# A change to a kernel

A Trainium2 kernel in Tile for eight cores. Each change is traced through the code before it is run; then its result is given, and at the end why.

## The inputs

From the reference program:

~~~python
D_MODEL = 1024
BATCH = 1
SEQ = 2048
DEPTH = 1
N_MIXERS = 3
NORM_EPS = 1e-6
NEG_INF = -1e30
RWKV_HEAD_DIM = 64
RWKV_HEADS = D_MODEL // RWKV_HEAD_DIM
DECAY_LORA = 64
ICLR_LORA = 64
VALUE_LORA = 32
GATE_LORA = 128
RWKV_GN_EPS = 64e-5
N_RWKV_LAYERS = len(range(0, DEPTH, N_MIXERS))
N_VRES = N_RWKV_LAYERS - 1
NSA_HEADS = 16
NSA_KV_GROUPS = 2
NSA_HEAD_DIM = D_MODEL // NSA_HEADS
CMP_BLOCK = 32
CMP_STRIDE = 16
CMP_HIDDEN = 256
SLC_BLOCK = 64
SLC_TOPK = 16
WINDOW = 512
Q_BLOCK = 128
FORCE_BONUS = 1e4
NSA_IN_DIM = NSA_HEADS * NSA_HEAD_DIM + 6 * NSA_KV_GROUPS * NSA_HEAD_DIM + 3 * NSA_HEADS
N_NSA_LAYERS = len(range(1, DEPTH, N_MIXERS))
GLA_HEADS = 4
GLA_KEY_DIM = D_MODEL // 2
GLA_VAL_DIM = D_MODEL
GLA_GATE_LORA = 16
GLA_TAU = 16.0
GLA_CHUNK = 64
GLA_NORM_EPS = 1e-5
GLA_IN_DIM = 2 * GLA_KEY_DIM + 2 * GLA_VAL_DIM + GLA_GATE_LORA
N_GLA_LAYERS = len(range(2, DEPTH, N_MIXERS))
D_FF = 2816
FFN_CONV = 3
~~~

The reference program's inputs, by name, type and shape, before any split over the cores:

~~~text
x: bfloat16 [1, 2048, 1024]
norm_g: bfloat16 [1, 4, 1024]
ffn_w_in: bfloat16 [1, 1024, 5632]
ffn_conv_w: bfloat16 [1, 3, 2816]
ffn_conv_b: bfloat16 [1, 2816]
ffn_w_out: bfloat16 [1, 2816, 1024]
rwkv_mu: bfloat16 [1, 6, 1024]
rwkv_w_rkv: bfloat16 [1, 3, 1024, 1024]
rwkv_w0: bfloat16 [1, 1024]
rwkv_w1: bfloat16 [1, 1024, 64]
rwkv_w2: bfloat16 [1, 64, 1024]
rwkv_a0: bfloat16 [1, 1024]
rwkv_a1: bfloat16 [1, 1024, 64]
rwkv_a2: bfloat16 [1, 64, 1024]
rwkv_g1: bfloat16 [1, 1024, 128]
rwkv_g2: bfloat16 [1, 128, 1024]
rwkv_k_k: bfloat16 [1, 1024]
rwkv_k_a: bfloat16 [1, 1024]
rwkv_r_k: bfloat16 [1, 16, 64]
rwkv_ln_w: bfloat16 [1, 1024]
rwkv_ln_b: bfloat16 [1, 1024]
rwkv_w_o: bfloat16 [1, 1024, 1024]
rwkv_v0: bfloat16 [0, 1024]
rwkv_v1: bfloat16 [0, 1024, 32]
rwkv_v2: bfloat16 [0, 32, 1024]
nsa_w_in: bfloat16 [0, 1024, 1840]
nsa_cmp_w1: bfloat16 [0, 2, 2048, 256]
nsa_cmp_b1: bfloat16 [0, 2, 256]
nsa_cmp_w2: bfloat16 [0, 2, 256, 64]
nsa_cmp_pe: bfloat16 [0, 2, 32, 64]
nsa_w_o: bfloat16 [0, 1024, 1024]
gla_w_in: bfloat16 [0, 1024, 3088]
gla_a_up: bfloat16 [0, 16, 512]
gla_a_bias: bfloat16 [0, 512]
gla_norm_w: bfloat16 [0, 256]
gla_w_o: bfloat16 [0, 1024, 1024]
~~~

## The kernel

This version passes the check below. Parts that the changes do not touch are left out, as marked.

~~~python
import math
import numpy as np
import ml_dtypes
import concourse.bass as bass
from concourse import mybir
from concourse.kernels.custom_comms.mesh import tile_mesh_allgather_device, tile_mesh_alltoall_device
BF = mybir.dt.bfloat16
F32 = mybir.dt.float32
AF = mybir.ActivationFunctionType
OP = mybir.AluOpType
AX = mybir.AxisListType
GROUPS = [list(range(8))]
D = 1024
NF = 22
EPS = 1e-6
EM = math.exp(-0.5)
def input_shard_spec():
    return {}
def _consts():
    cols = {}
    mats = []
    pos = 0
    def add(name, m):
        nonlocal pos
        m = np.asarray(m, np.float32)
        assert m.shape[0] == 128
        cols[name] = (pos, pos + m.shape[1])
        pos += m.shape[1]
        mats.append(m)
# ... lines 30 to 67 left out
def kernel(tc, ins, outs):
    nc = tc.nc
    A, T = nc.scalar, nc.tensor
# ... lines 71 to 81 left out
    def fsz(ap):
        n = 1
        for d in ap.shape[1:]:
            n *= d
        return n
    def act(o, i, f, bias=0.0, scale=1.0, **kw):
        cost["act"] += 0.1 + fsz(o) / 1200.0 + (0.09 if not isinstance(scale, float) else 0)
        return A.activation(o, i, f, bias=bias, scale=scale, **kw)
    class Eng:
        def __init__(self, e, name, base, per):
            self.e, self.name, self.base, self.per = e, name, base, per
        def __getattr__(self, n):
            f = getattr(self.e, n)
            def g(o, *a, **kw):
                cost[self.name] += self.base + fsz(o) * self.per
                return f(o, *a, **kw)
            return g
    V = Eng(nc.vector, "dve", 0.08, 0.0009)
    P = Eng(nc.gpsimd, "pool", 0.1, 0.0018)
    def mm(o, l, r, start=True, stop=True):
        c = max(0.03, fsz(r) / 2100.0)
        if fsz(l) <= 64 and l.shape[0] <= 64:
            c *= 0.55
        cost["pe"] += c
        return T.matmul(o, l, r, start=start, stop=stop, skip_group_check=True)
    class Sched:
        def __init__(self):
            self.streams, self.done = [], {}
            self.t = 0.0
            self.free = {"act": 0.0, "dve": 0.0, "pool": 0.0}
        def add(self, name, prio, gen, deps=()):
            self.streams.append([prio, name, gen, tuple(deps), 0.0])
        def run(self):
            while self.streams:
                best = None
                for st in self.streams:
                    if any(d not in self.done for d in st[3]):
                        continue
                    rdy = max([st[4]] + [self.done[d] for d in st[3]])
                    late = max(0.0, rdy - self.t)
                    key = (0 if late <= 0.05 else late, st[0])
                    if best is None or key < best[0]:
                        best = (key, st, rdy)
                _, st, rdy = best
                for k in cost:
                    cost[k] = 0.0
                self.t = max(self.t, rdy)
                try:
                    lat = next(st[2]) or 0.0
                    fin = False
                except StopIteration:
                    lat, fin = 0.0, True
                self.t += cost["pe"]
                r = self.t + 0.2
                for k in self.free:
                    if cost[k]:
                        self.free[k] = max(self.free[k], r) + cost[k]
                        r = max(r, self.free[k])
                st[4] = r + 0.15 + lat
                if fin:
                    self.done[st[1]] = st[4]
                    self.streams.remove(st)
    with tc.sbuf_pool(name="keep", bufs=1) as keep:
        cst = keep.tile([128, cnp.shape[1]], BF, name="cst")
        C = {k: cst[:, a:b] for k, (a, b) in ccols.items()}
        i64 = C["xinit"][:, 0:64]
        xt = keep.tile([128, 2, D], BF, name="xt")
        xh = keep.tile([1, D], BF, name="xh", tag="kxh")
        rtab = keep.tile([128, 9], F32, name="rtab")
        prow = keep.tile([96, 128], BF, name="prow")
        crow = keep.tile([88, 128], BF, name="crow")
        par = keep.tile([128, 96], F32, name="par")
        cpar = keep.tile([128, 88], F32, name="cpar")
        kas = keep.tile([128, 2, 8], F32, name="kas")
        ha0 = keep.tile([128, 8], F32, name="ha0")
        wl = keep.tile([128, 8, 256], BF, name="wl", tag="kwl")
        w2 = keep.tile([65, D], BF, name="w2", tag="kw2")
        a2 = keep.tile([128, D], BF, name="a2", tag="ka2")
        g2 = keep.tile([128, D], BF, name="g2")
        rhrk = keep.tile([128, 8, 2], BF, name="rhrk")
        small = keep.tile([128, 64], F32, name="small")
        epsn = keep.tile([128, 4], F32, name="epsn")
        x = ins["x"]
        S = nc.sync
        S.dma_start(out=xt[:], in_=x[0, bass.ds(pid * 256, 256), :].rearrange("(t p) d -> p t d", p=128))
        S.dma_start(out=cst[:], in_=cdram[:, :])
        S.dma_start(out=prow[0:48], in_=ins["rwkv_mu"][0].rearrange("c (k p) -> (c k) p", p=128))
        S.dma_start(out=prow[80:88], in_=ins["norm_g"][0, 0].rearrange("(k p) -> k p", p=128))
        S.dma_start(out=xh[:], in_=x[0, bass.ds((pid * 256 + 2047) % 2048, 1), :])
        S.dma_start(out=rtab[:], in_=tdram[bass.ds(pid, 1), :, :].rearrange("o p f -> (o p) f"))
        for n, nm in ((48, "rwkv_k_k"), (56, "rwkv_k_a"), (64, "rwkv_a0")):
            S.dma_start(out=prow[n:n + 8], in_=ins[nm][0].rearrange("(k p) -> k p", p=128))
        S.dma_start(out=prow[72:80], in_=ins["rwkv_r_k"][0].rearrange("(k h) n -> k (h n)", h=2))
        S.dma_start(out=prow[88:96], in_=ins["norm_g"][0, 2].rearrange("(k p) -> k p", p=128))
        S.dma_start(out=wl[:, :, 0:64], in_=ins["rwkv_w1"][0].rearrange("(k p) n -> p k n", p=128))
        S.dma_start(out=wl[:, :, 64:128], in_=ins["rwkv_a1"][0].rearrange("(k p) n -> p k n", p=128))
        S.dma_start(out=wl[:, :, 128:256], in_=ins["rwkv_g1"][0].rearrange("(k p) n -> p k n", p=128))
        S.dma_start(out=w2[0:64], in_=ins["rwkv_w2"][0])
        S.dma_start(out=w2[64:65], in_=ins["rwkv_w0"][0:1, :])
        S.dma_start(out=a2[64:128], in_=ins["rwkv_a2"][0])
# ... lines 182 to 187 left out
        wrr = wpool.tile([128, 8, D], BF, name="wrr")
        wrk_ = wpool.tile([128, 8, D], BF, name="wrk_")
        wv = keep.tile([128, 8, D], BF, name="wv", tag="wvo")
# ... lines 191 to 195 left out
        S.dma_start(out=g2[:], in_=ins["rwkv_g2"][0])
        S.dma_start(out=crow[0:66], in_=ins["ffn_conv_w"][0].rearrange("s (f p) -> (s f) p", p=128))
        S.dma_start(out=crow[66:88], in_=ins["ffn_conv_b"][0].rearrange("(f p) -> f p", p=128))
        wos = ins["rwkv_w_o"][0].rearrange("(k p) n -> p k n", p=128)
        wis = ins["ffn_w_in"][0].rearrange("(k p) (j n) -> p k j n", p=128, j=2)
        p1ctx = tc.sbuf_pool(name="ph1", bufs=1)
        p1 = p1ctx.__enter__()
        psctx = tc.psum_pool(name="ps", bufs=2)
        ps = psctx.__enter__()
        def bank(tag, dt=F32):
            tag = "X" if tag == "X" else "bk"
            return ps.tile([128, 512 if dt == F32 else 1024], dt, name=tag, tag=tag, bufs=2 if tag == "X" else 6)
        b16 = p1.tile([128, 4, 2048], BF, name="b16", tag="b16")
        b12 = p1.tile([128, 6144], BF, name="b12", tag="b12")
# ... lines 210 to 217 left out
        xmv = p1.tile([128, 8, 256], BF, name="xmv", tag="Qq")
        xmr = p1.tile([128, 8, 256], BF, name="xmr")
        xmk = p1.tile([128, 8, 256], BF, name="xmk")
        V.memset(small[:], 1.0)
        act(small[0:1, 60:61], small[0:1, 61:62], AF.Exp)
        MU, KK, KA, A0, RK, G0, G2 = 0, 48, 56, 64, 72, 80, 88
        def mu(c, k=None):
            return par[:, MU + c * 8:MU + c * 8 + 8] if k is None else par[:, MU + c * 8 + k:MU + c * 8 + k + 1]
# ... lines 226 to 232 left out
        rh = p1.tile([1, 1], BF, name="rh")
        dg = p1.tile([128, 2, 128], BF, name="dg")
        pt = bank("sc", BF)
# ... lines 236 to 238 left out
            V.tensor_scalar(dg[:, t], C["ident"], small[:, 8 + t:9 + t], None, OP.mult)
# ... lines 240 to 273 left out
        def sw(ap, k8=True):
            return ap.rearrange("p k (t s n) -> p k t s n", t=2, s=2)
# ... lines 276 to 286 left out
        sched = Sched()
        hw = p1.tile([65, 256], BF, name="hw")
        haT = p1.tile([128, 256], BF, name="haT")
        sigw = p1.tile([128, 2, D], BF, name="sigw")
        tha = p1.tile([128, 8, 256], BF, name="tha")
        sg = p1.tile([128, 256], BF, name="sg")
        sgt = p1.tile([128, 256], BF, name="sgt")
# ... lines 294 to 309 left out
        def genLora():
            for t in range(2):
                for hf in range(2):
                    zp = bank("L")
                    mm(zp[:], hw[:, t * 128:t * 128 + 128], w2[:, hf * 512:hf * 512 + 512])
                    sl = sigw[:, t, hf * 512:hf * 512 + 512]
                    act(sl, zp[:], AF.Tanh, scale=0.5)
                    V.tensor_scalar(sl, sl, 0.5, 0.5, OP.mult, OP.add)
                    yield
            for p2 in range(4):
                zp = bank("inv")
                for i in range(2):
                    p = 2 * p2 + i
                    mm(zp[:, i * 256:i * 256 + 256], a2[64:128, p * 128:p * 128 + 128], haT[64:128])
                for i in range(2):
                    p = 2 * p2 + i
                    act(tha[:, p], zp[:, i * 256:i * 256 + 256], AF.Tanh, scale=0.5, bias=ha0[:, p:p + 1])
                yield
        pwctx = tc.sbuf_pool(name="pw", bufs=2, side="right")
        pw = pwctx.__enter__()
        KPS, KKB = {}, {}
        rsT = pw.tile([16, 256], BF, name="rsT", bufs=1)
        def newton(y, x, tmp):
            V.tensor_scalar(y.bitcast(mybir.dt.int32), x.bitcast(mybir.dt.int32), -0.5, 1597463007.0, OP.mult, OP.add)
            for _ in range(3):
                V.tensor_tensor(tmp, y, y, OP.mult)
                V.tensor_tensor(tmp, tmp, x, OP.mult)
                V.tensor_scalar(tmp, tmp, -0.5, 1.5, OP.mult, OP.add)
                V.tensor_tensor(y, y, tmp, OP.mult)
        def genK():
            ssb = ps.tile([128, 512], F32, name="X", tag="X", bufs=2)
            ssv = ssb[:, 0:32].rearrange("p (t h) -> p t h", t=2)
            sqs = {}
            def ssmm(p):
                for t in range(2):
                    mm(ssv[:, t, 2 * p:2 * p + 2], sqs[p][:, t * 128:t * 128 + 128], C["hones"])
            for p in range(8):
                kpj = bank("pj")
                for k in range(8):
                    mm(kpj[:, 0:256], wr[1][:, k, p * 128:p * 128 + 128], xmk[:, k], k == 0, k == 7)
                kkb = pw.tile([128, 256], BF, name="kkb", bufs=8)
                KKB[p] = kkb
                act(kkb[:], kpj[:, 0:256], AF.Identity, scale=par[:, KK + p:KK + p + 1])
                kf = pw.tile([128, 256], BF, name="kf", tag="kkn")
                P.tensor_scalar(kf[:], tha[:, p], kas[:, 0, p:p + 1], kas[:, 1, p:p + 1], OP.mult, OP.add)
                kp = pw.tile([128, 4, 64], BF, name="kp", bufs=8)
                KPS[p] = kp
                V.tensor_tensor(kp[:].rearrange("p c n -> p (c n)"), kpj[:, 0:256], kf[:], OP.mult)
                sq = pw.tile([128, 256], BF, name="sq", tag="sq")
                P.tensor_tensor(sq[:], kkb[:], kkb[:], OP.mult)
                sqs[p] = sq
                yield
                if p:
                    ssmm(p - 1)
            yield
            ssmm(7)
            nt = pw.tile([128, 3, 32], F32, name="nt", bufs=1)
            V.tensor_scalar(nt[:, 0], ssb[:, 0:32], 1e-24, None, OP.max)
            newton(nt[:, 1], nt[:, 0], nt[:, 2])
            rst = pw.tile([128, 2, 16], BF, name="rst", bufs=1)
            V.tensor_copy(rst[:].rearrange("p t h -> p (t h)"), nt[:, 1])
            yield
            tp = bank("sc", BF)
            for t in range(2):
                T.transpose(tp[0:16, t * 128:t * 128 + 128], rst[:, t], C["ident"])
            V.tensor_copy(rsT[:], tp[0:16, 0:256])
        vu = p1.tile([128, 2, D], BF, name="vu")
        HV = p1.tile([128, 4, 16, 64], BF, name="HV")
        vmean = p1.tile([128, 2, 16], F32, name="vmean")
# ... lines 379 to 395 left out
        lts = p1.tile([128, 8, 2, 4, 128], BF, name="lts", tag="b16")
        QX = p1.tile([128, 6144], BF, name="QX", tag="b12")
        Qt = QX[:, 0:2048].rearrange("p (q c n) -> p q c n", q=8, c=4)
        Xh = QX[:, 2048:5120].rearrange("p (q c n) -> p q c n", q=8, c=3)
        pay = p1.tile([128, 8, 128], BF, name="pay")
        PC = p1.tile([128, 8, 4], F32, name="PC")
        bon = p1.tile([128, 2, 16], F32, name="bon")
        AR, BKT, RH = {}, {}, {}
        def genA(p):
# ... lines 405 to 411 left out
            PR = pw.tile([128, 4, 65], BF, name="PR")
            PB = pw.tile([128, 4, 65], BF, name="PB")
# ... lines 414 to 416 left out
            rs = pw.tile([128, 4, 64], BF, name="rs")
# ... lines 418 to 420 left out
            kkn = pw.tile([128, 4, 64], BF, name="kkn", tag="kkn")
            V.tensor_tensor(kkn[:].rearrange("p c n -> p (c n)"), bcp[:, 0:256], KKB[p][:], OP.mult)
            na = pw.tile([128, 256], BF, name="na")
# ... lines 424 to 427 left out
            ar = pw.tile([128, 2, 4, 64], BF, name="ar", bufs=6)
            AR[p] = ar
            bk = pw.tile([128, 2, 4, 64], BF, name="bk")
            V.tensor_tensor(ar[:, 0], kkn[:], PR[:, :, 0:64], OP.mult)
            V.tensor_tensor(ar[:, 1], rs[:], PR[:, :, 1:65], OP.mult)
            def v4(ap):
                return ap.rearrange("p (t s) n -> p t s n", t=2)
# ... lines 435 to 438 left out
            rb = pw.tile([128, 256], BF, name="rb", tag="sq")
# ... lines 440 to 442 left out
            for h in range(2):
                L = bank("L")
# ... lines 445 to 458 left out
            bkt = pw.tile([128, 4, 128], BF, name="bkt", bufs=6)
# ... lines 460 to 473 left out
            rh0 = pw.tile([128, 2, 2, 128], BF, name="rh0", bufs=6)
            RH[p] = rh0
            act(rh0[:].rearrange("p t j n -> p (t j n)"), rp[:], AF.Copy)
        def units(g):
            for i in range(2):
                for h in range(2):
                    for t in range(2):
                        for e in range(2):
                            yield 2 * g + i, h, 2 * t + e, slice(e * 64, e * 64 + 64), (i * 2 + h) * 2 + t
        def genB(g):
            def ibank():
                b = bank("inv")
                return b, b[:].rearrange("p (u n) -> p u n", u=8)
            def bc(nm):
                return C[nm].unsqueeze(1).broadcast_to([128, 8, 64])
            Tn = pw.tile([128, 8, 64], BF, name="Tn", bufs=4)
            Tt = pw.tile([128, 8, 64], BF, name="Tt", bufs=4)
# ... lines 491 to 498 left out
            for lv in (2, 4, 8, 16, 32):
# ... lines 500 to 503 left out
                Ym = pw.tile([128, 8, 64], BF, name="Ym", bufs=2)
                V.tensor_tensor(Ym[:], bv, bc(f"m{lv}"), OP.mult)
                yield
                Tt2 = pw.tile([128, 8, 64], BF, name="Tt", bufs=4)
# ... lines 508 to 511 left out
                if lv != 32:
                    Tn2 = pw.tile([128, 8, 64], BF, name="Tn", bufs=4)
# ... lines 514 to 520 left out
            GS, NTS = {}, {}
            for i in range(2):
# ... lines 523 to 531 left out
                Gs = pw.tile([128, 2, 128], BF, name="Gs", bufs=4)
# ... lines 533 to 538 left out
            for i in range(2):
# ... lines 540 to 556 left out
                NT = pw.tile([128, 4, 64], BF, name="NT", bufs=4)
# ... lines 558 to 562 left out
            XV = {}
            for i in range(2):
                p = 2 * g + i
                Gs, bkt = GS[i], BKT[p]
                X = bank("X")
# ... lines 568 to 596 left out
        with tc.manual_schedule(engines={mybir.EngineType.PE, mybir.EngineType.Activation, mybir.EngineType.DVE, mybir.EngineType.Pool}):
# ... lines 598 to 606 left out
            sched.run()
        wo = keep.tile([128, 8, D], BF, name="wo", tag="wvo")
        for q in range(4):
            S.dma_start(out=wo[:, 2 * q:2 * q + 2, :], in_=wos[:, 2 * q:2 * q + 2, :])
        lnw = keep.tile([128, D], BF, name="lnw")
        lnb = keep.tile([128, D], BF, name="lnb", tag="kw2")
        rg1 = keep.tile([128, D], BF, name="rg1", tag="ka2")
        rg3 = keep.tile([128, D], BF, name="rg3", tag="kxh")
        S.dma_start(out=lnw[:], in_=ins["rwkv_ln_w"][0:1, :].broadcast_to([128, D]))
        S.dma_start(out=lnb[:], in_=ins["rwkv_ln_b"][0:1, :].broadcast_to([128, D]))
        S.dma_start(out=rg1[:], in_=ins["norm_g"][0, 1:2, :].broadcast_to([128, D]))
        S.dma_start(out=rg3[:], in_=ins["norm_g"][0, 3:4, :].broadcast_to([128, D]))
        pwctx.__exit__(None, None, None)
        w2pool_ctx.__exit__(None, None, None)
        wictx = tc.sbuf_pool(name="wi", bufs=1, side="right", reuse_waits="tile")
        wip = wictx.__enter__()
        FQ = [(0, 6), (6, 12), (12, 17), (17, 22)]
        wiq = []
        def load_wi(pool, q, gate=None):
            f0, f1 = FQ[q]
            n = (f1 - f0) * 128
            w = pool.tile([128, 8, 2, n], BF, name=f"wi{q}")
            wiq.append(w)
            if gate is not None:
                V.tensor_copy(w[0:1, 0:8:2, :, 0], gate.rearrange("o (a b) -> o a b", b=2))
            for k in range(0, 8, 2):
                for j in range(2):
                    S.dma_start(out=w[:, k:k + 2, j], in_=wis[:, k:k + 2, j, f0 * 128:f1 * 128])
        payin = p1.tile([128, 8, 128], BF, name="payin")
        tile_mesh_alltoall_device(tc, payin[:], pay[:], replica_groups=GROUPS)
        So = p1.tile([128, 8, 64], BF, name="So")
        V.memset(So[:, 0], 0.0)
        V.tensor_copy(So[:, 1], payin[:, 0, 64:128])
        for r in range(1, 7):
            sp = bank("sc")
            for h in range(2):
                hs = slice(h * 64, h * 64 + 64)
                mm(sp[hs, 0:64], payin[hs, r, 0:64], So[hs, r])
            V.tensor_tensor(So[:, r + 1], sp[:, 0:64], payin[:, r, 64:128], OP.add)
        Sin = p1.tile([128, 8, 64], BF, name="Sin")
        tile_mesh_alltoall_device(tc, Sin[:], So[:], replica_groups=GROUPS)
        Qq = p1.tile([128, 8, 4, 64], BF, name="Qq", tag="Qq")
        for p in range(8):
            qp = bank("sc")
            qv = qp[:, 0:192].rearrange("p (c n) -> p c n", c=3)
            for c in range(1, 4):
                for h in range(2):
                    hs = slice(h * 64, h * 64 + 64)
                    mm(qv[hs, c - 1], Xh[hs, p, c - 1, 0:64], Qt[hs, p, c])
            V.tensor_scalar(Qq[:, p, 1:4], qv, PC[:, p, 0:1], None, OP.mult)
            P.tensor_scalar(Qq[:, p, 0], Qt[:, p, 0], PC[:, p, 0:1], None, OP.mult)
        Gz = p1.tile([128, 2, D], BF, name="Gz", tag="xmr")
        Bz = p1.tile([128, 2, D], BF, name="Bz", tag="xmk")
        for t in range(2):
            V.tensor_tensor(Bz[:, t].rearrange("p (h n) -> p h n", h=16), vu[:, t].rearrange("p (h n) -> p h n", h=16),
                            bon[:, t].unsqueeze(2).broadcast_to([128, 16, 64]), OP.mult)
            V.tensor_tensor(Bz[:, t], Bz[:, t], lnb[:], OP.add)
            for hf in range(2):
                sl = slice(hf * 512, hf * 512 + 512)
                gp = bank("pj")
                mm(gp[:], sg[:, t * 128:t * 128 + 128], g2[:, sl])
                V.tensor_tensor(Gz[:, t, sl], gp[:], lnw[:, sl], OP.mult)
                V.tensor_tensor(Bz[:, t, sl], Bz[:, t, sl], gp[:], OP.mult)
        psctx.__exit__(None, None, None)
        yctx = tc.psum_pool(name="py", bufs=1, reuse_waits="tile")
        py = yctx.__enter__()
        psctx = tc.psum_pool(name="ps2", bufs=2, reuse_waits="tile")
        ps = psctx.__enter__()
        Y = {(t, h): py.tile([128, 512], F32, name=f"Y{t}{h}") for t in range(2) for h in range(2)}
        zz = p1.tile([1, 512], BF, name="zz")
        V.memset(zz[:], 0.0)
        for t in (1, 0):
            for h in range(2):
                mm(Y[t, h][:], zz[0:1, 0:128], zz[0:1, :], True, False)
                hs = slice(h * 64, h * 64 + 64)
                for p in range(8):
                    for e in range(2):
                        c = 2 * t + e
                        vo = 64 - e * 64
                        mm(Y[t, h][vo:vo + 64, p * 64:p * 64 + 64], lts[:, p, h, c, 64:128], HV[:, c, 2 * p + h, :], False, True)
                for p in range(8):
                    for e in range(2):
                        c = 2 * t + e
                        vo = 64 - e * 64
                        if c:
                            mm(Y[t, h][vo:vo + 64, p * 64:p * 64 + 64], Qt[hs, p, c], Xh[hs, p, c - 1, 64:128], False, True)
        load_wi(wip, 0, Sin[0:1, 0, 0:8])
        zb = p1.tile([128, 2, D], BF, name="zb", tag="sigw")
        hb = keep.tile([128, 2, D], F32, name="hb")
        hnb = QX[:, 5120:6144]
        hnT = keep.tile([128, 8, 258], BF, name="hnT")
        gv_ = p1.tile([128, 2, 2, 8], F32, name="gv_")
        rstd = p1.tile([128, 2, 2, 8], F32, name="rstd")
        ntmp = p1.tile([128, 16], F32, name="ntmp")
        sqb = p1.tile([128, 512], BF, name="sqb")
        zT = p1.tile([128, 8, 256], BF, name="zT", tag="tha")
        halo_out = keep.tile([128, 8, 16], BF, name="halo_out")
        halo_in = keep.tile([128, 16], BF, name="halo_in")
        for t in (1, 0):
            for h in range(2):
# ... lines 707 to 712 left out
                act(sqb[:], Y[t, h][:], AF.Square)
                V.tensor_reduce(gv_[:, t, h], sqb[:].rearrange("p (q n) -> p q n", q=8), AX.X, OP.add)
            V.tensor_scalar(gv_[:, t], gv_[:, t], 1.0 / 64, 64e-5, OP.mult, OP.add)
            newton(rstd[:, t].rearrange("p h q -> p (h q)"), gv_[:, t].rearrange("p h q -> p (h q)"), ntmp[:])
            for h in range(2):
                def pv(ap):
                    return ap.rearrange("p (q h n) -> p q h n", q=8, h=2)[:, :, h]
                zv = pv(zb[:, t])
                V.tensor_tensor(zv, Y[t, h][:].rearrange("p (q n) -> p q n", q=8),
                                rstd[:, t, h].unsqueeze(2).broadcast_to([128, 8, 64]), OP.mult)
                V.tensor_tensor(zv, zv, pv(Gz[:, t]), OP.mult)
                V.tensor_tensor(zv, zv, pv(Bz[:, t]), OP.add)
            for q in range(2):
                zp = ps.tile([128, 512], F32, name="tr")
# ... lines 727 to 730 left out
                if q:
                    V.tensor_copy(zo, zp[:].rearrange("p (a n) -> p a n", a=4))
                else:
                    act(zo, zp[:].rearrange("p (a n) -> p a n", a=4), AF.Copy)
            ops = []
            for hf in range(2):
                op = ps.tile([128, 512], F32, name="wo")
                ops.append(op)
                for k in range(8):
                    mm(op[:], zT[:, k, t * 128:t * 128 + 128], wo[:, k, hf * 512:hf * 512 + 512], k == 0, k == 7)
                act(sqb[:], op[:], AF.Square, accum_out=small[:, 16 + hf:17 + hf])
            so = 16 + 8 * t
            V.tensor_tensor(small[:, so + 2:so + 3], small[:, 16:17], small[:, 17:18], OP.add)
            P.tensor_scalar(small[:, so + 3:so + 4], small[:, so + 2:so + 3], 1.0 / D, EPS, OP.mult, OP.add)
            P.tensor_tensor(small[:, so + 4:so + 5], small[:, so + 3:so + 4], epsn[:, 3:4], OP.pow)
            for hf in range(2):
                sl = slice(hf * 512, hf * 512 + 512)
                V.scalar_tensor_tensor(hb[:, t, sl], ops[hf][:], small[:, so + 4:so + 5], rg1[:, sl], OP.mult, OP.mult)
                V.tensor_tensor(hb[:, t, sl], hb[:, t, sl], xt[:, t, sl], OP.add)
            act(hnb, hb[:, t], AF.Square, accum_out=small[:, so + 5:so + 6])
            P.tensor_scalar(small[:, so + 6:so + 7], small[:, so + 5:so + 6], 1.0 / D, EPS, OP.mult, OP.add)
            P.tensor_tensor(small[:, so + 7:so + 8], small[:, so + 6:so + 7], epsn[:, 3:4], OP.pow)
            V.tensor_scalar(hnb, hb[:, t], small[:, so + 7:so + 8], None, OP.mult)
            for q in range(2):
                tp = ps.tile([128, 1024], BF, name="tr")
                for k4 in range(4):
                    k = 4 * q + k4
                    T.transpose(tp[:, k4 * 128:k4 * 128 + 128], hnb[:, k * 128:k * 128 + 128], C["ident"])
                for k4 in range(4):
                    k = 4 * q + k4
                    o = hnT[:, k, 2 + t * 128:130 + t * 128]
                    i = tp[:, k4 * 128:k4 * 128 + 128]
                    if k4 % 2:
                        act(o, i, AF.Identity, scale=par[:, G2 + k:G2 + k + 1])
                    else:
                        V.tensor_scalar(o, i, par[:, G2 + k:G2 + k + 1], None, OP.mult)
# ... lines 767 to 769 left out
        hsel = keep.tile([128, 16, 8], F32, name="hsel")
        V.tensor_tensor(hsel[:].rearrange("p f r -> p r f"), halo_out[:], rtab[:, 0:8].unsqueeze(2).broadcast_to([128, 8, 16]), OP.mult)
        hred = keep.tile([128, 16], F32, name="hred")
        V.tensor_reduce(hred[:], hsel[:], AX.X, OP.add)
        V.tensor_copy(hnT[:, :, 0:2], hred[:].rearrange("p (k n) -> p k n", k=8))
        load_wi(wip, 1, halo_out[0:1, 0, 0:8])
        load_wi(wip, 2, halo_out[0:1, 0, 0:8])
# ... lines 777 to 779 left out
        with tc.sbuf_pool(name="ffn", bufs=1, reuse_waits="tile") as fp, \
                tc.sbuf_pool(name="ffw", bufs=3, reuse_waits="tile") as fw, \
                tc.psum_pool(name="ps3", bufs=2, reuse_waits="tile") as ps:
            wout = fp.tile([128, NF, D], BF, name="wout")
            load_wi(fp, 3)
# ... lines 785 to 787 left out
            ctp = ps.tile([128, 1024], BF, name="up", tag="up")
            T.transpose(ctp[:, 0:88], crow[:], C["ident"][0:88, 0:88])
            V.tensor_copy(cpar[:], ctp[:, 0:88])
            actT = fp.tile([128, NF, 256], BF, name="actT")
            for f in range(NF):
# ... lines 793 to 795 left out
                up = ps.tile([128, 512], F32, name="up")
                for k in range(8):
                    mm(up[:, 0:256], wt[:, k, 1, fo:fo + 128], hnT[:, k, 2:258], k == 0, k == 7)
                gt = ps.tile([128, 512], F32, name="gt")
                for k in range(8):
                    mm(gt[:, 0:258], wt[:, k, 0, fo:fo + 128], hnT[:, k, :], k == 0, k == 7)
                c1 = fw.tile([128, 256], F32, name="c1")
# ... lines 803 to 805 left out
                sl = fw.tile([128, 256], BF, name="sl")
# ... lines 807 to 809 left out
            evctx = tc.sbuf_pool(name="evp", bufs=1, side="right", reuse_waits="tile")
            evp = evctx.__enter__()
            ev = evp.tile([128, 2, 8, D], BF, name="ev")
            ob = evp.tile([128, 2, D], BF, name="ob")
            junk2 = evp.tile([128, 512], BF, name="junk2")
            orow = out.rearrange("o (r t p) d -> o p r t d", r=8, p=128)[0]
            for t in range(2):
                ops = []
                b0 = 40 + 8 * t
                for hf in range(2):
                    op = ps.tile([128, 512], F32, name="fo", bufs=4)
# ... lines 821 to 827 left out
                for hf in range(2):
                    sl = slice(hf * 512, hf * 512 + 512)
                    fo_ = evp.tile([128, 512], F32, name="fot", bufs=2)
# ... lines 831 to 837 left out
~~~

## The check

Each version is built for the chip and then run in the instruction-level simulator with its race detector on. The run must end, and the outputs must be finite and agree with the reference within bounds. A version can fail by a data race, a semaphore race, a deadlock, NaN or inf, wrong values, a read of memory that it has not written, or a refusal by the build. The simulator fills memory that was never written with NaN and refuses most reads of bytes that still belong to an earlier tile. Tile gives a tile its slot at its first write; tiles of one tag take their slots in the order in which the code first writes them, while other ready work may be reordered; a deadlock over slots is found when the kernel is built.

## Change 1, to the kernel above

~~~diff
--- before.py
+++ after.py
@@ -105,7 +105,8 @@
         cost["pe"] += c
         return T.matmul(o, l, r, start=start, stop=stop, skip_group_check=True)
     class Sched:
-        def __init__(self):
+        def __init__(self, filler=None):
+            self.filler = filler
             self.streams, self.done = [], {}
             self.t = 0.0
             self.free = {"act": 0.0, "dve": 0.0, "pool": 0.0}
@@ -123,6 +124,8 @@
                     if best is None or key < best[0]:
                         best = (key, st, rdy)
                 _, st, rdy = best
+                if self.filler is not None and rdy - self.t > 0.3:
+                    self.filler(int((rdy - self.t) / 0.26))
                 for k in cost:
                     cost[k] = 0.0
                 self.t = max(self.t, rdy)
@@ -202,9 +205,16 @@
         p1 = p1ctx.__enter__()
         psctx = tc.psum_pool(name="ps", bufs=2)
         ps = psctx.__enter__()
+        warm = keep.tile([128, 512], BF, name="warm")
+        V.memset(warm[:], 0.0)
+        def filler(n):
+            if n > 0:
+                w = ps.tile([128, 512], F32, name="dm", tag="dm", bufs=1)
+                for _ in range(n):
+                    mm(w[:], warm[:, 0:128], warm[:])
         def bank(tag, dt=F32):
             tag = "X" if tag == "X" else "bk"
-            return ps.tile([128, 512 if dt == F32 else 1024], dt, name=tag, tag=tag, bufs=2 if tag == "X" else 6)
+            return ps.tile([128, 512 if dt == F32 else 1024], dt, name=tag, tag=tag, bufs=2 if tag == "X" else 5)
         b16 = p1.tile([128, 4, 2048], BF, name="b16", tag="b16")
         b12 = p1.tile([128, 6144], BF, name="b12", tag="b12")
         tmpv = b16[:, 0].rearrange("p (k n) -> p k n", k=8)
@@ -284,7 +294,7 @@
             qs = slice(4 * q, 4 * q + 4)
             V.tensor_tensor(xmr[:, qs], xmr[:, qs], yT[:, qs, 2:258], OP.add)
         xm = {"r": xmr, "k": xmk, "v": xmv}
-        sched = Sched()
+        sched = Sched(filler)
         hw = p1.tile([65, 256], BF, name="hw")
         haT = p1.tile([128, 256], BF, name="haT")
         sigw = p1.tile([128, 2, D], BF, name="sigw")
@@ -594,6 +604,29 @@
                 p = 2 * g + i
                 V.tensor_scalar(pay[:, p, 0:64], XV[i][:, 3, 0:64], PC[:, p, 0:1], None, OP.mult)
                 act(pay[:, p, 64:128], XV[i][:, 3, 64:128], AF.Copy)
+        LD = {}
+        def genLd():
+            wo = keep.tile([128, 8, D], BF, name="wo", tag="wvo")
+            for q in range(4):
+                S.dma_start(out=wo[:, 2 * q:2 * q + 2, :], in_=wos[:, 2 * q:2 * q + 2, :])
+            lnw = keep.tile([128, D], BF, name="lnw")
+            lnb = keep.tile([128, D], BF, name="lnb", tag="kw2")
+            rg1 = keep.tile([128, D], BF, name="rg1", tag="ka2")
+            rg3 = keep.tile([128, D], BF, name="rg3", tag="kxh")
+            S.dma_start(out=lnw[:], in_=ins["rwkv_ln_w"][0:1, :].broadcast_to([128, D]))
+            S.dma_start(out=lnb[:], in_=ins["rwkv_ln_b"][0:1, :].broadcast_to([128, D]))
+            S.dma_start(out=rg1[:], in_=ins["norm_g"][0, 1:2, :].broadcast_to([128, D]))
+            S.dma_start(out=rg3[:], in_=ins["norm_g"][0, 3:4, :].broadcast_to([128, D]))
+            LD.update(wo=wo, lnw=lnw, lnb=lnb, rg1=rg1, rg3=rg3)
+            yield
+        def genBz():
+            Bz = p1.tile([128, 2, D], BF, name="Bz", tag="xmk")
+            LD["Bz"] = Bz
+            for t in range(2):
+                P.tensor_tensor(Bz[:, t].rearrange("p (h n) -> p h n", h=16), vu[:, t].rearrange("p (h n) -> p h n", h=16),
+                                bon[:, t].unsqueeze(2).broadcast_to([128, 16, 64]), OP.mult)
+                P.tensor_tensor(Bz[:, t], Bz[:, t], LD["lnb"][:], OP.add)
+            yield
         with tc.manual_schedule(engines={mybir.EngineType.PE, mybir.EngineType.Activation, mybir.EngineType.DVE, mybir.EngineType.Pool}):
             sched.add("lora", 0, genLora())
             sched.add("K", 1, genK(), ["lora"])
@@ -604,105 +637,119 @@
             for g in range(4):
                 deps = [f"A{2 * g}", f"A{2 * g + 1}"] + ([f"B{g - 2}"] if g > 1 else [])
                 sched.add(f"B{g}", 12 + 6 * g, genB(g), deps)
+            sched.add("ld", 3, genLd(), ["lora", "V"])
+            sched.add("bz", 40, genBz(), ["ld", "A7"])
             sched.run()
-        wo = keep.tile([128, 8, D], BF, name="wo", tag="wvo")
-        for q in range(4):
-            S.dma_start(out=wo[:, 2 * q:2 * q + 2, :], in_=wos[:, 2 * q:2 * q + 2, :])
-        lnw = keep.tile([128, D], BF, name="lnw")
-        lnb = keep.tile([128, D], BF, name="lnb", tag="kw2")
-        rg1 = keep.tile([128, D], BF, name="rg1", tag="ka2")
-        rg3 = keep.tile([128, D], BF, name="rg3", tag="kxh")
-        S.dma_start(out=lnw[:], in_=ins["rwkv_ln_w"][0:1, :].broadcast_to([128, D]))
-        S.dma_start(out=lnb[:], in_=ins["rwkv_ln_b"][0:1, :].broadcast_to([128, D]))
-        S.dma_start(out=rg1[:], in_=ins["norm_g"][0, 1:2, :].broadcast_to([128, D]))
-        S.dma_start(out=rg3[:], in_=ins["norm_g"][0, 3:4, :].broadcast_to([128, D]))
+        wo, lnw, rg1, rg3, Bz = (LD[k] for k in ("wo", "lnw", "rg1", "rg3", "Bz"))
         pwctx.__exit__(None, None, None)
         w2pool_ctx.__exit__(None, None, None)
+        ptctx = tc.sbuf_pool(name="pt", bufs=1, side="right", reuse_waits="tile")
+        pt_ = ptctx.__enter__()
         wictx = tc.sbuf_pool(name="wi", bufs=1, side="right", reuse_waits="tile")
         wip = wictx.__enter__()
         FQ = [(0, 6), (6, 12), (12, 17), (17, 22)]
         wiq = []
-        def load_wi(pool, q, gate=None):
+        def load_wi(pool, q):
             f0, f1 = FQ[q]
             n = (f1 - f0) * 128
             w = pool.tile([128, 8, 2, n], BF, name=f"wi{q}")
             wiq.append(w)
-            if gate is not None:
-                V.tensor_copy(w[0:1, 0:8:2, :, 0], gate.rearrange("o (a b) -> o a b", b=2))
             for k in range(0, 8, 2):
                 for j in range(2):
                     S.dma_start(out=w[:, k:k + 2, j], in_=wis[:, k:k + 2, j, f0 * 128:f1 * 128])
-        payin = p1.tile([128, 8, 128], BF, name="payin")
-        tile_mesh_alltoall_device(tc, payin[:], pay[:], replica_groups=GROUPS)
-        So = p1.tile([128, 8, 64], BF, name="So")
-        V.memset(So[:, 0], 0.0)
-        V.tensor_copy(So[:, 1], payin[:, 0, 64:128])
-        for r in range(1, 7):
-            sp = bank("sc")
-            for h in range(2):
-                hs = slice(h * 64, h * 64 + 64)
-                mm(sp[hs, 0:64], payin[hs, r, 0:64], So[hs, r])
-            V.tensor_tensor(So[:, r + 1], sp[:, 0:64], payin[:, r, 64:128], OP.add)
-        Sin = p1.tile([128, 8, 64], BF, name="Sin")
-        tile_mesh_alltoall_device(tc, Sin[:], So[:], replica_groups=GROUPS)
-        Qq = p1.tile([128, 8, 4, 64], BF, name="Qq", tag="Qq")
-        for p in range(8):
-            qp = bank("sc")
-            qv = qp[:, 0:192].rearrange("p (c n) -> p c n", c=3)
-            for c in range(1, 4):
-                for h in range(2):
-                    hs = slice(h * 64, h * 64 + 64)
-                    mm(qv[hs, c - 1], Xh[hs, p, c - 1, 0:64], Qt[hs, p, c])
-            V.tensor_scalar(Qq[:, p, 1:4], qv, PC[:, p, 0:1], None, OP.mult)
-            P.tensor_scalar(Qq[:, p, 0], Qt[:, p, 0], PC[:, p, 0:1], None, OP.mult)
-        Gz = p1.tile([128, 2, D], BF, name="Gz", tag="xmr")
-        Bz = p1.tile([128, 2, D], BF, name="Bz", tag="xmk")
-        for t in range(2):
-            V.tensor_tensor(Bz[:, t].rearrange("p (h n) -> p h n", h=16), vu[:, t].rearrange("p (h n) -> p h n", h=16),
-                            bon[:, t].unsqueeze(2).broadcast_to([128, 16, 64]), OP.mult)
-            V.tensor_tensor(Bz[:, t], Bz[:, t], lnb[:], OP.add)
-            for hf in range(2):
-                sl = slice(hf * 512, hf * 512 + 512)
-                gp = bank("pj")
-                mm(gp[:], sg[:, t * 128:t * 128 + 128], g2[:, sl])
-                V.tensor_tensor(Gz[:, t, sl], gp[:], lnw[:, sl], OP.mult)
-                V.tensor_tensor(Bz[:, t, sl], Bz[:, t, sl], gp[:], OP.mult)
         psctx.__exit__(None, None, None)
         yctx = tc.psum_pool(name="py", bufs=1, reuse_waits="tile")
         py = yctx.__enter__()
         psctx = tc.psum_pool(name="ps2", bufs=2, reuse_waits="tile")
         ps = psctx.__enter__()
-        Y = {(t, h): py.tile([128, 512], F32, name=f"Y{t}{h}") for t in range(2) for h in range(2)}
+        def tr():
+            return ps.tile([128, 512], F32, name="tr", tag="tr", bufs=2)
+        def filler2(n):
+            if n > 0:
+                w = tr()
+                for _ in range(n):
+                    mm(w[:], warm[:, 0:128], warm[:])
+        payin = p1.tile([128, 8, 128], BF, name="payin")
+        So = p1.tile([128, 8, 64], BF, name="So")
+        Sin = p1.tile([128, 8, 64], BF, name="Sin")
+        Qq = p1.tile([128, 8, 4, 64], BF, name="Qq", tag="Qq")
+        Gz = p1.tile([128, 2, D], BF, name="Gz", tag="xmr")
         zz = p1.tile([1, 512], BF, name="zz")
-        V.memset(zz[:], 0.0)
-        for t in (1, 0):
-            for h in range(2):
-                mm(Y[t, h][:], zz[0:1, 0:128], zz[0:1, :], True, False)
-                hs = slice(h * 64, h * 64 + 64)
-                for p in range(8):
-                    for e in range(2):
-                        c = 2 * t + e
-                        vo = 64 - e * 64
-                        mm(Y[t, h][vo:vo + 64, p * 64:p * 64 + 64], lts[:, p, h, c, 64:128], HV[:, c, 2 * p + h, :], False, True)
-                for p in range(8):
-                    for e in range(2):
-                        c = 2 * t + e
-                        vo = 64 - e * 64
-                        if c:
-                            mm(Y[t, h][vo:vo + 64, p * 64:p * 64 + 64], Qt[hs, p, c], Xh[hs, p, c - 1, 64:128], False, True)
-        load_wi(wip, 0, Sin[0:1, 0, 0:8])
         zb = p1.tile([128, 2, D], BF, name="zb", tag="sigw")
-        hb = keep.tile([128, 2, D], F32, name="hb")
-        hnb = QX[:, 5120:6144]
+        hb = keep.tile([128, 2, D], BF, name="hb")
         hnT = keep.tile([128, 8, 258], BF, name="hnT")
         gv_ = p1.tile([128, 2, 2, 8], F32, name="gv_")
         rstd = p1.tile([128, 2, 2, 8], F32, name="rstd")
-        ntmp = p1.tile([128, 16], F32, name="ntmp")
-        sqb = p1.tile([128, 512], BF, name="sqb")
+        ntmp = p1.tile([128, 2, 16], F32, name="ntmp")
         zT = p1.tile([128, 8, 256], BF, name="zT", tag="tha")
         halo_out = keep.tile([128, 8, 16], BF, name="halo_out")
         halo_in = keep.tile([128, 16], BF, name="halo_in")
-        for t in (1, 0):
+        hsel = keep.tile([128, 16, 8], F32, name="hsel")
+        hred = keep.tile([128, 16], F32, name="hred")
+        gsc = keep.tile([1, 4], BF, name="gsc")
+        YY = {t: py.tile([128, 2, 512], F32, name=f"Y{t}", tag=f"Y{t}") for t in range(2)}
+        Y = {(t, h): YY[t][:, h, :] for t in range(2) for h in range(2)}
+        V.memset(zz[:], 0.0)
+        V.memset(So[:, 0], 0.0)
+        tile_mesh_alltoall_device(tc, payin[:], pay[:], replica_groups=GROUPS)
+        post = Sched(filler2)
+        def genChain():
+            yield 3.2
+            V.tensor_copy(So[:, 1], payin[:, 0, 64:128])
+            yield
+            for r in range(1, 7):
+                sp = tr()
+                for h in range(2):
+                    hs = slice(h * 64, h * 64 + 64)
+                    mm(sp[hs, 0:64], payin[hs, r, 0:64], So[hs, r])
+                V.tensor_tensor(So[:, r + 1], sp[:, 0:64], payin[:, r, 64:128], OP.add)
+                yield
+            tile_mesh_alltoall_device(tc, Sin[:], So[:], replica_groups=GROUPS)
+            yield 2.3
+            S.dma_start(out=gsc[0:1, 0:1], in_=Sin[0:1, 0, 0:1])
+            load_wi(wip, 0)
+        def genQ():
+            for p in range(8):
+                qp = tr()
+                qv = qp[:, 0:192].rearrange("p (c n) -> p c n", c=3)
+                for c in range(1, 4):
+                    for h in range(2):
+                        hs = slice(h * 64, h * 64 + 64)
+                        mm(qv[hs, c - 1], Xh[hs, p, c - 1, 0:64], Qt[hs, p, c])
+                if p % 2:
+                    V.tensor_scalar(Qq[:, p, 1:4], qv, PC[:, p, 0:1], None, OP.mult)
+                else:
+                    act(Qq[:, p, 1:4], qv, AF.Identity, scale=PC[:, p, 0:1])
+                P.tensor_scalar(Qq[:, p, 0], Qt[:, p, 0], PC[:, p, 0:1], None, OP.mult)
+                yield
+        def genG():
+            for t in range(2):
+                for hf in range(2):
+                    sl = slice(hf * 512, hf * 512 + 512)
+                    gp = tr()
+                    mm(gp[:], sg[:, t * 128:t * 128 + 128], g2[:, sl])
+                    gs = pt_.tile([128, 512], BF, name="gs", tag="gsb", bufs=2)
+                    act(gs[:], gp[:], AF.Copy)
+                    V.tensor_tensor(Gz[:, t, sl], gs[:], lnw[:, sl], OP.mult)
+                    V.tensor_tensor(Bz[:, t, sl], Bz[:, t, sl], gs[:], OP.mult)
+                    yield
+        def genY0(t, h):
+            hs = slice(h * 64, h * 64 + 64)
+            mm(Y[t, h], zz[0:1, 0:128], zz[0:1, :], True, False)
+            for p in range(8):
+                for e in range(2):
+                    c = 2 * t + e
+                    vo = 64 - e * 64
+                    mm(Y[t, h][vo:vo + 64, p * 64:p * 64 + 64], lts[:, p, h, c, 64:128], HV[:, c, 2 * p + h, :], False, True)
+            yield
+            for p in range(8):
+                for e in range(2):
+                    c = 2 * t + e
+                    vo = 64 - e * 64
+                    if c:
+                        mm(Y[t, h][vo:vo + 64, p * 64:p * 64 + 64], Qt[hs, p, c], Xh[hs, p, c - 1, 64:128], False, True)
+        def genT(t):
+            so = 16 + 8 * t
             for h in range(2):
                 hs = slice(h * 64, h * 64 + 64)
                 for p in range(8):
@@ -710,70 +757,88 @@
                         c = 2 * t + e
                         vo = 64 - e * 64
                         mm(Y[t, h][vo:vo + 64, p * 64:p * 64 + 64], Qq[hs, p, c], Sin[hs, p], False, True)
-                act(sqb[:], Y[t, h][:], AF.Square)
-                V.tensor_reduce(gv_[:, t, h], sqb[:].rearrange("p (q n) -> p q n", q=8), AX.X, OP.add)
-            V.tensor_scalar(gv_[:, t], gv_[:, t], 1.0 / 64, 64e-5, OP.mult, OP.add)
-            newton(rstd[:, t].rearrange("p h q -> p (h q)"), gv_[:, t].rearrange("p h q -> p (h q)"), ntmp[:])
+                sq = pt_.tile([128, 512], BF, name="sqt", tag="sqt", bufs=2)
+                act(sq[:], Y[t, h], AF.Square)
+                V.tensor_reduce(gv_[:, t, h], sq[:].rearrange("p (q n) -> p q n", q=8), AX.X, OP.add)
+                yield
+            x = gv_[:, t].rearrange("p h q -> p (h q)")
+            y = rstd[:, t].rearrange("p h q -> p (h q)")
+            nt = ntmp[:, t]
+            V.tensor_scalar(x, x, 16.0 / 64, 16 * 64e-5, OP.mult, OP.add)
+            V.tensor_scalar(y.bitcast(mybir.dt.int32), x.bitcast(mybir.dt.int32), -0.5, 1597463007.0, OP.mult, OP.add)
+            for it in range(2):
+                V.tensor_tensor(nt, y, y, OP.mult)
+                V.scalar_tensor_tensor(nt, nt, 1.0 if it == 0 else 0.25, x, OP.mult, OP.mult)
+                V.scalar_tensor_tensor(y, nt, -3.0, y, OP.add, OP.mult)
+            yield 0.8
+            def pv(ap, h):
+                return ap.rearrange("p (q h n) -> p q h n", q=8, h=2)[:, :, h]
             for h in range(2):
-                def pv(ap):
-                    return ap.rearrange("p (q h n) -> p q h n", q=8, h=2)[:, :, h]
-                zv = pv(zb[:, t])
-                V.tensor_tensor(zv, Y[t, h][:].rearrange("p (q n) -> p q n", q=8),
+                V.tensor_tensor(pv(zb[:, t], h), Y[t, h].rearrange("p (q n) -> p q n", q=8),
                                 rstd[:, t, h].unsqueeze(2).broadcast_to([128, 8, 64]), OP.mult)
-                V.tensor_tensor(zv, zv, pv(Gz[:, t]), OP.mult)
-                V.tensor_tensor(zv, zv, pv(Bz[:, t]), OP.add)
+            V.tensor_tensor(zb[:, t], zb[:, t], Gz[:, t], OP.mult)
+            V.tensor_tensor(zb[:, t], zb[:, t], Bz[:, t], OP.add)
+            yield
             for q in range(2):
-                zp = ps.tile([128, 512], F32, name="tr")
+                zp = tr()
                 for p4 in range(4):
                     p = 4 * q + p4
                     mm(zp[:, p4 * 128:p4 * 128 + 128], zb[:, t, p * 128:p * 128 + 128], C["perm"])
                 zo = zT[:, 4 * q:4 * q + 4, t * 128:t * 128 + 128]
-                if q:
-                    V.tensor_copy(zo, zp[:].rearrange("p (a n) -> p a n", a=4))
-                else:
-                    act(zo, zp[:].rearrange("p (a n) -> p a n", a=4), AF.Copy)
-            ops = []
-            for hf in range(2):
-                op = ps.tile([128, 512], F32, name="wo")
-                ops.append(op)
-                for k in range(8):
-                    mm(op[:], zT[:, k, t * 128:t * 128 + 128], wo[:, k, hf * 512:hf * 512 + 512], k == 0, k == 7)
-                act(sqb[:], op[:], AF.Square, accum_out=small[:, 16 + hf:17 + hf])
-            so = 16 + 8 * t
-            V.tensor_tensor(small[:, so + 2:so + 3], small[:, 16:17], small[:, 17:18], OP.add)
-            P.tensor_scalar(small[:, so + 3:so + 4], small[:, so + 2:so + 3], 1.0 / D, EPS, OP.mult, OP.add)
+                act(zo, zp[:].rearrange("p (a n) -> p a n", a=4), AF.Copy)
+            yield
+            if t == 1:
+                op = ps.tile([128, 1024], F32, name="wo", tag="wo", bufs=1)
+            else:
+                op = py.tile([128, 1024], F32, name="wo0", tag="Y1")
+            for k in range(8):
+                for hf in range(2):
+                    mm(op[:, hf * 512:hf * 512 + 512], zT[:, k, t * 128:t * 128 + 128], wo[:, k, hf * 512:hf * 512 + 512], k == 0, k == 7)
+            jk = pt_.tile([128, 1024], BF, name="jk", tag="jk", bufs=2)
+            act(jk[:], op[:], AF.Square, accum_out=small[:, so:so + 1])
+            P.tensor_scalar(small[:, so + 3:so + 4], small[:, so:so + 1], 1.0 / D, EPS, OP.mult, OP.add)
             P.tensor_tensor(small[:, so + 4:so + 5], small[:, so + 3:so + 4], epsn[:, 3:4], OP.pow)
-            for hf in range(2):
-                sl = slice(hf * 512, hf * 512 + 512)
-                V.scalar_tensor_tensor(hb[:, t, sl], ops[hf][:], small[:, so + 4:so + 5], rg1[:, sl], OP.mult, OP.mult)
-                V.tensor_tensor(hb[:, t, sl], hb[:, t, sl], xt[:, t, sl], OP.add)
-            act(hnb, hb[:, t], AF.Square, accum_out=small[:, so + 5:so + 6])
+            yield 1.0
+            V.scalar_tensor_tensor(hb[:, t], op[:], small[:, so + 4:so + 5], rg1[:], OP.mult, OP.mult)
+            V.tensor_tensor(hb[:, t], hb[:, t], xt[:, t], OP.add)
+            jk = pt_.tile([128, 1024], BF, name="jk", tag="jk", bufs=2)
+            act(jk[:], hb[:, t], AF.Square, accum_out=small[:, so + 5:so + 6])
             P.tensor_scalar(small[:, so + 6:so + 7], small[:, so + 5:so + 6], 1.0 / D, EPS, OP.mult, OP.add)
             P.tensor_tensor(small[:, so + 7:so + 8], small[:, so + 6:so + 7], epsn[:, 3:4], OP.pow)
-            V.tensor_scalar(hnb, hb[:, t], small[:, so + 7:so + 8], None, OP.mult)
+            yield 1.0
+            V.tensor_scalar(dg[:, t], C["ident"], small[:, so + 7:so + 8], None, OP.mult)
+            yield
             for q in range(2):
-                tp = ps.tile([128, 1024], BF, name="tr")
+                tp = tr()
                 for k4 in range(4):
                     k = 4 * q + k4
-                    T.transpose(tp[:, k4 * 128:k4 * 128 + 128], hnb[:, k * 128:k * 128 + 128], C["ident"])
-                for k4 in range(4):
-                    k = 4 * q + k4
-                    o = hnT[:, k, 2 + t * 128:130 + t * 128]
-                    i = tp[:, k4 * 128:k4 * 128 + 128]
-                    if k4 % 2:
-                        act(o, i, AF.Identity, scale=par[:, G2 + k:G2 + k + 1])
-                    else:
-                        V.tensor_scalar(o, i, par[:, G2 + k:G2 + k + 1], None, OP.mult)
+                    mm(tp[:, k4 * 128:k4 * 128 + 128], hb[:, t, k * 128:k * 128 + 128], dg[:, t])
+                if q == 0:
+                    V.tensor_tensor(hnT[:, 0:4, 2 + t * 128:130 + t * 128], tp[:].rearrange("p (k n) -> p k n", k=4),
+                                    par[:, G2:G2 + 4].unsqueeze(2).broadcast_to([128, 4, 128]), OP.mult)
+                else:
+                    for k4 in range(4):
+                        k = 4 * q + k4
+                        act(hnT[:, k, 2 + t * 128:130 + t * 128], tp[:, k4 * 128:k4 * 128 + 128], AF.Identity, scale=par[:, G2 + k:G2 + k + 1])
             if t == 1:
                 V.tensor_copy(halo_in[:].rearrange("p (k n) -> p k n", k=8), hnT[:, :, 256:258])
                 tile_mesh_allgather_device(tc, halo_out[:], halo_in[:], "R P F -> S P R F", replica_groups=GROUPS)
-        hsel = keep.tile([128, 16, 8], F32, name="hsel")
-        V.tensor_tensor(hsel[:].rearrange("p f r -> p r f"), halo_out[:], rtab[:, 0:8].unsqueeze(2).broadcast_to([128, 8, 16]), OP.mult)
-        hred = keep.tile([128, 16], F32, name="hred")
-        V.tensor_reduce(hred[:], hsel[:], AX.X, OP.add)
-        V.tensor_copy(hnT[:, :, 0:2], hred[:].rearrange("p (k n) -> p k n", k=8))
-        load_wi(wip, 1, halo_out[0:1, 0, 0:8])
-        load_wi(wip, 2, halo_out[0:1, 0, 0:8])
+                S.dma_start(out=gsc[0:1, 1:2], in_=halo_out[0:1, 0, 0:1])
+                load_wi(wip, 1)
+                load_wi(wip, 2)
+            yield
+        with tc.manual_schedule(engines={mybir.EngineType.PE, mybir.EngineType.Activation, mybir.EngineType.DVE, mybir.EngineType.SP}):
+            post.add("chain", 0, genChain())
+            for i, (t, h) in enumerate(((1, 0), (1, 1), (0, 0), (0, 1))):
+                post.add(f"y{t}{h}", 5, genY0(t, h))
+            post.add("q", 4, genQ())
+            post.add("g", 3, genG())
+            for i, t in enumerate((1, 0)):
+                post.add(f"T{t}", 10 + i, genT(t), ["chain", "q", "g", f"y{t}0", f"y{t}1"])
+            post.run()
+            V.tensor_tensor(hsel[:].rearrange("p f r -> p r f"), halo_out[:], rtab[:, 0:8].unsqueeze(2).broadcast_to([128, 8, 16]), OP.mult)
+            V.tensor_reduce(hred[:], hsel[:], AX.X, OP.add)
+            V.tensor_copy(hnT[:, :, 0:2], hred[:].rearrange("p (k n) -> p k n", k=8))
         psctx.__exit__(None, None, None)
         yctx.__exit__(None, None, None)
         p1ctx.__exit__(None, None, None)
@@ -807,6 +872,7 @@
                 act(sl[:], c1[:], AF.Silu)
                 V.tensor_tensor(actT[:, f], up[:, 0:256], sl[:], OP.mult)
             wictx.__exit__(None, None, None)
+            ptctx.__exit__(None, None, None)
             evctx = tc.sbuf_pool(name="evp", bufs=1, side="right", reuse_waits="tile")
             evp = evctx.__enter__()
             ev = evp.tile([128, 2, 8, D], BF, name="ev")
~~~

### Trace

1. Hunks in order.
 - `Sched` gains `filler`, called when the next stream is over 0.3 late.
 - `warm` (keep, 1024 B) is added with PSUM tag `dm` bufs=1; `bk` goes from 6 to 5.
 - `genLd` moves the `wo/lnw/lnb/rg1/rg3` loads into the first manual schedule; `genBz` does the same for part of `Bz`, on Pool.
 - A right-side pool `pt` is added; `load_wi` loses its gate; `hb` becomes BF; `hnb` and `sqb` go.
 - The post phase becomes streams under a second `Sched`, with SP ordered by hand and Pool not. PSUM is `Y0`, `Y1`, `tr`×2 and `wo`.
 - `ptctx` exits after `wictx`.

2. PSUM space. First phase: `bk` 5 + `X` 2 + `dm` 1 = 8 banks. Second: `YY[t]` is [128,2,512] F32, 4096 B, two banks each, so 4; `tr` 2; `wo` [128,1024] F32 bufs=1, 2. The total is 8. `wo0` takes tag `Y1`, also 4096 B. Both phases fit exactly.

3. Does the filler disturb live data? `w = ps.tile(... tag="dm", bufs=1)` has its own bank, and only TensorE touches it. `warm` is filled by `V.memset(warm[:], 0.0)` before any matmul reads it. `filler2` uses `tr()`, so a `tr` tile held across a yield would matter. `genChain` reads `sp` before its yield; `genQ` reads `qv`, `genG` reads `gp`, and `genT` reads `zp` and `tp`, each before the next yield. No `tr` tile is open when `filler2` runs.

4. Can five `bk` slots block in the first phase? `genLora` and `genK` empty each `bk` bank before the next yield, and in `genB` the printed `Ym` evacuation also precedes its yield. Most of the remaining `bank` calls of `genA`, `genB` and `genV` are left out, so how many tiles stay open there is not visible. Nothing printed holds more than one across a yield.

5. Early loads. `wo` shares `wvo` with `wv`, `lnb` shares `kw2` with `w2`, `rg1` shares `ka2` with `a2`. Stream `ld` waits on `["lora", "V"]`; the `w2` and `a2` reads are in `genLora`, and the `V` projection's reads of `wv` belong to that stream. `xh` (for `rg3`) is used before `Sched` starts. Each new tile is written after its predecessor's readers are traced, so Tile's release order holds. SP is free in this schedule, so no queue cycle forms.

6. `genBz` reuses `xmk`, whose printed reader is `genK`, and reads `bon` and `vu`. It depends on `ld` and `A7`, with priority 40. Could it read `bon` columns of an unfinished `A6`? The lines that write `bon` and the dependencies of the A streams are left out. Priority 40 is behind every printed stream, but lateness comes before priority in the key, so the printed text leaves this open rather than failed. `lnb` comes from `LD`, which `ld` has filled.

7. Name checks. `wo, lnw, rg1, rg3, Bz` are rebound from `LD` after `sched.run()`, and `genG` and `genT` read all but `rg3` later. `tr` resolves `ps` at call time, and `post.run()` ends before the FFN rebinds `ps`. `x` in `genT` is local.

8. Y accumulation. `genY0` starts with `mm(Y[t, h], zz.., True, False)` over 128 partitions and 512 columns, one bank. The Trainium skill (PSUM) says a `first_mm` clears only the 2 KiB bank of its output, on the quadrants written. `Y[t,0]` and `Y[t,1]` are different banks of one tile, so interleaved streams do not clear each other. All later writes carry `False`. `T{t}` depends on `y{t}0` and `y{t}1`, whose last matmuls run after their yield, before `done` is set. In `op`, `hf` is inside `k`, but each half is its own bank with its own start at `k == 0`.

9. `wo0` in slot `Y1`. If T0 wrote it before T1's last read of `YY[1]` was traced, PE would wait behind itself. T1's last read is the `pv(zb[:, t], h)` multiply, its fourth piece; T0 writes `wo0` in its sixth. Both become available after the chain, with T1 at priority 10 and T0 at 11, and equal piece costs on shared queues keep T1 ahead. T0 does not overtake by two pieces. The `wo` slot is used only by t=1.

10. Newton arithmetic. x = 16X, seed y ≈ 1/√x. Trip 0: nt = y²x, y = (nt−3)y = −2y₁. Trip 1: nt = 4y₁²·0.25·x = y₁²x, y = (nt−3)(−2y₁) = 2y₁(3−y₁²x) = 4y₂. Since y₂ ≈ 1/(4√X), y = 1/√X. A seed error near 3.5% becomes about 0.2%, then a few 1e-6. The missing third trip does no harm.

11. New normalisation. `mm(tp, hb[:, t, k-block], dg[:, t])` gives hbᵀ·diag(rstd), shape [128 features, 128 tokens], matching the removed scale-then-transpose. `dg` is [128,2,128] BF, written by DVE first. The G2 product broadcasts `par[:, G2:G2+4]` to [128,4,128], with one PSUM input only. `scalar_tensor_tensor` over `op[:]` also has one PSUM input; the advanced page of the Trainium skill allows one instruction to read several PSUM banks. BF16 `hb` costs rounding on the order of the output's own.

12. `small` columns: t=1 uses 24, 27 to 31; t=0 uses 16, 19 to 23. They are disjoint, and the old shared 16/17 are gone.

13. SP order by hand: `gsc` read of `Sin`, `wi0`, `gsc` read of `halo_out`, `wi1`, `wi2`. Each wait is on something earlier that needs no later SP entry: `Sin` needs `So`, the allgather needs `hnT`, and neither needs `wi`. `wiq` fills in order 0,1,2,3. Dropping the DVE gate write removes only a delay, since the DMAs fill all of `w`. The comms helpers' insides are not printed.

14. SBUF in the FFN. Right: `wi` 24576+24576+20480 = 69632, `pt` 2048+2048+4096 = 8192. Left: `ffn` 45056+20480+11264 = 76800; printed `fw` 3×(1024+512) = 4608; keep without `cst` about 46620. The sum is 205852 against about 208 KiB usable per the SBUF page, leaving about 7,000 for `cst`. Its named blocks (ident, perm, five masks, xinit, hones) need about 2.2 KB; `_consts` and some FFN lines are left out. The printed total fits. The right pools exit in stack order.

15. Weighing. No certain fault stands. Open risks are five `bk` slots, `bon` before `A6`, and the helpers under hand order. The riskiest new access is `wo0` over `Y1`, closed by T1's earlier `pv(zb[:, t], h)` reads and its priority. The forecast is a pass.

Verdict before the run: it passes the check (chance of passing: 71 in 100).

### Result

The version passed the check.

## Why change 1 passed

A near version deadlocked:

~~~text
concourse.bass_interp.DeadlockException: Deadlock detected!
Tile jk_3747 (needed by I-3748, InstActivation from kernel.py::89) is waiting for a slot of tag 'jk' (without tag= or offset=, a tile's tag is its name) of pool 'pt' (bufs=1); all of that tag's slots are held by jk_3706.
If the tiles on a line above must be live at the same time, raise bufs= for their tag or give some of them another tag.
Core 0, ins I-3749, InstTensorScalarPtr from kernel.py::97 deadlocked waiting for instruction I-3748, InstActivation from kernel.py::89 to complete in instruction I-3749
[cut]
~~~

From that version to this one (the hunks that bear on the fault; 4 others are left out):

~~~diff
--- before.py
+++ after.py
@@ -787,9 +788,12 @@
                 act(zo, zp[:].rearrange("p (a n) -> p a n", a=4), AF.Copy)
             yield
-            op = ps.tile([128, 1024], F32, name="wo", tag="wo", bufs=1)
+            if t == 1:
+                op = ps.tile([128, 1024], F32, name="wo", tag="wo", bufs=1)
+            else:
+                op = py.tile([128, 1024], F32, name="wo0", tag="Y1")
             for k in range(8):
                 for hf in range(2):
                     mm(op[:, hf * 512:hf * 512 + 512], zT[:, k, t * 128:t * 128 + 128], wo[:, k, hf * 512:hf * 512 + 512], k == 0, k == 7)
-            jk = pt_.tile([128, 1024], BF, name="jk", tag="jk", bufs=1)
+            jk = pt_.tile([128, 1024], BF, name="jk", tag="jk", bufs=2)
             act(jk[:], op[:], AF.Square, accum_out=small[:, so:so + 1])
             P.tensor_scalar(small[:, so + 3:so + 4], small[:, so:so + 1], 1.0 / D, EPS, OP.mult, OP.add)
@@ -798,4 +802,5 @@
             V.scalar_tensor_tensor(hb[:, t], op[:], small[:, so + 4:so + 5], rg1[:], OP.mult, OP.mult)
             V.tensor_tensor(hb[:, t], hb[:, t], xt[:, t], OP.add)
+            jk = pt_.tile([128, 1024], BF, name="jk", tag="jk", bufs=2)
             act(jk[:], hb[:, t], AF.Square, accum_out=small[:, so + 5:so + 6])
             P.tensor_scalar(small[:, so + 6:so + 7], small[:, so + 5:so + 6], 1.0 / D, EPS, OP.mult, OP.add)
~~~

The change lets two `genT` streams interleave by hand order, so a scratch tag shared by both must have a slot that is free when the next writer comes up, or that is freed without an instruction behind the waiting writer. The place most easily broken is `jk`. Here each use takes its own tile, `jk = pt_.tile([128, 1024], BF, name="jk", tag="jk", bufs=2)`, once before `act(jk[:], op[:], AF.Square, ...)` and again after `yield 1.0` before `act(jk[:], hb[:, t], AF.Square, ...)`. No `jk` tile spans a yield, and nothing reads one afterwards.

The near version allocated one `jk` per stream with `bufs=1` and wrote it a second time past `yield 1.0`. The message says the waiting `jk` needs a slot of pool 'pt' (bufs=1) held by another `jk`. With one tile per stream, one stream's first square was issued on ACT while the other stream's tile, by priority T1's, still had its second square to come, later on the same hand-ordered ACT queue: the slot waits for an instruction behind the waiter. The message does not name which stream owns which tile.

`wo` also had one slot and a tile held across a yield: `op` is read after `yield 1.0` by `scalar_tensor_tensor`, though that read is on DVE and does not by itself put PE behind its own queue. Now t=0 takes `wo0` in tag `Y1`, whose last reads by T1 come before T1's own `wo` matmuls. The message blames only `jk`.

On a chip. No chip run of this version is shown, and a pass in the simulator leaves that open.

The trace in hindsight. The forecast was right. Step 9 covers the `wo0` change, which the message does not blame; no step counts `jk` slots against its writes, which is where the near version stopped. Step 9's reason, "equal piece costs on shared queues keep T1 ahead", is a scheduling estimate, not a computed order; the pass shows only that no deadlock came of it. Its "PE would wait behind itself" is too strong: T1's last read of `YY[1]` is on DVE, so PE would wait behind itself if T1's own matmuls into `YY[1]` also came later, or if that read stood behind T0's own DVE read of `wo0`, but not in every such order.

Step 4 stands on the printed lines: `genK` holds only `ssb` across its yields, and that is an `X` bank; for `bk` the printed lines show none held.

Steps 4, 6 and 13 left doubts on omitted lines; the pass settles five `bk` slots, `bon` and hand order for the checker. Step 14's `cst` figure is a guess. The 0.2% after one Newton trip in step 10 recounts: 1.5 × 0.035² ≈ 0.0018.

To carry over. When generators are interleaved under a hand-fixed engine order, count for each shared tag the tiles that stay in use across a yield against `bufs`, scratch outputs that nobody reads included.
